# A change to a kernel

A Trainium2 kernel in Tile for eight cores. Each change is traced through the code before it is run; then its result is given, and at the end why.

## The inputs

From the reference program:

~~~python
D_MODEL = 1024
BATCH = 1
SEQ = 256
DEPTH = 1
GRID_W = 64
CTX_LEN = 256
N_HEADS = 8
N_KV_HEADS = 2
Q_PER_KV = N_HEADS // N_KV_HEADS
HEAD_DIM = 64
ATTN_WIDTH = N_HEADS * HEAD_DIM
KV_WIDTH = N_KV_HEADS * HEAD_DIM
WINDOW = 128
ATTN_BLOCK = 128
SGU_HEADS = 8
SGU_HEAD_DIM = 64
SGU_WIDTH = SGU_HEADS * SGU_HEAD_DIM
SGU_CHUNK = 128
MIX_WIDTH = ATTN_WIDTH + SGU_WIDTH
KV_START = ATTN_WIDTH
KV_END = ATTN_WIDTH + 2 * KV_WIDTH
IN_WIDTH = KV_END + 2 * SGU_WIDTH
N_EXPERTS = 32
TOP_K = 4
D_FF_EXPERT = 1024
SWIGLU_LIMIT = 7.0
SWIGLU_ALPHA = 1.702
MOE_BLOCK = 256
ROPE_THETA = 10000.0
EPS = 1e-6
N_MOD = 6
kernel_name = "hybrid_swa_sgu_moe_dit_block"
_drawn_inputs = setup_float32
def setup_float32(seed: int = 0) -> dict:
    key = jax.random.key(0)
    ks = jax.random.split(key, 27)
    f32 = jnp.float32
    def nrm(k, shape, scale):
        return jax.random.normal(k, shape, f32) * scale
    def gain(k, shape):
        return 1.0 + 0.02 * jax.random.normal(k, shape, f32)
    L = DEPTH
    return {
        "x": nrm(ks[0], (BATCH, SEQ, D_MODEL), 1.0),
        "c": nrm(ks[1], (BATCH, D_MODEL), 1.0),
        "ctx": nrm(ks[2], (BATCH, CTX_LEN, D_MODEL), 1.0),
        "c_ctx": nrm(ks[3], (D_MODEL,), 1.0),
        "w_ada": nrm(ks[4], (L, D_MODEL, N_MOD * D_MODEL), 0.5 * D_MODEL ** -0.5),
        "b_ada": nrm(ks[5], (L, N_MOD * D_MODEL), 0.02),
        "g_pre_mix": gain(ks[6], (L, D_MODEL)),
        "g_post_mix": gain(ks[7], (L, D_MODEL)),
        "g_pre_ffn": gain(ks[8], (L, D_MODEL)),
        "g_post_ffn": gain(ks[9], (L, D_MODEL)),
        "w_in": nrm(ks[10], (L, D_MODEL, IN_WIDTH), D_MODEL ** -0.5),
        "b_in": nrm(ks[11], (L, IN_WIDTH), 0.02),
        "attn_sink": nrm(ks[12], (L, N_HEADS), 0.5),
        "sgu_ln_g": gain(ks[13], (L, SGU_WIDTH)),
        "sgu_ln_b": nrm(ks[14], (L, SGU_WIDTH), 0.02),
        "sgu_w": nrm(ks[15], (L, SGU_HEADS, SGU_CHUNK, SGU_CHUNK), SGU_CHUNK ** -0.5),
        "sgu_b": gain(ks[16], (L, SGU_HEADS, SGU_CHUNK)),
        "g_attn_out": gain(ks[17], (L, ATTN_WIDTH)),
        "g_sgu_out": gain(ks[18], (L, SGU_WIDTH)),
        "w_out": nrm(ks[19], (L, MIX_WIDTH, D_MODEL), MIX_WIDTH ** -0.5),
        "b_out": nrm(ks[20], (L, D_MODEL), 0.02),
        "w_router": nrm(ks[21], (L, D_MODEL, N_EXPERTS), D_MODEL ** -0.5),
        "b_router": nrm(ks[22], (L, N_EXPERTS), 0.01),
        "w_gate_up": nrm(ks[23], (L, N_EXPERTS, D_MODEL, 2 * D_FF_EXPERT), D_MODEL ** -0.5),
        "b_gate_up": nrm(ks[24], (L, N_EXPERTS, 2 * D_FF_EXPERT), 0.02),
        "w_down": nrm(ks[25], (L, N_EXPERTS, D_FF_EXPERT, D_MODEL), D_FF_EXPERT ** -0.5),
        "b_down": nrm(ks[26], (L, N_EXPERTS, D_MODEL), 0.02),
    }
def setup_float32(seed=0):
    import zlib
    import numpy as np
    out = dict(_drawn_inputs(seed))
    spreads = {}
    factors = {'g_pre_mix': 3.45,
     'g_post_mix': 3.133,
     'g_post_ffn': 8.0,
     'attn_sink': 8.0,
     'sgu_ln_g': 5.034,
     'sgu_ln_b': 4.182,
     'sgu_b': 8.0,
     'g_attn_out': 6.46,
     'g_sgu_out': 4.519,
     'b_out': 4.286,
     'b_router': 3.298,
     'b_gate_up': 8.0,
     'b_down': 8.0}
    for name, (base, spread) in spreads.items():
        noise = np.random.default_rng([zlib.crc32(name.encode()), seed]).standard_normal(out[name].shape)
        drawn = base * np.exp(spread * noise) if base else spread * noise
        out[name] = jnp.asarray(drawn.astype(out[name].dtype))
    for name, factor in factors.items():
        out[name] = (out[name] * factor).astype(out[name].dtype)
    return out
def setup_inputs():
    return {k: jnp.asarray(v).astype(jnp.bfloat16) for k, v in setup_float32(0).items()}
~~~

## The kernel

This version passes the check below. Parts that the changes do not touch are left out, as marked.

~~~python
import numpy as np
import ml_dtypes
from contextlib import ExitStack
import concourse.bass as bass
import concourse.tile as tile
from concourse import mybir
BF = mybir.dt.bfloat16
F32 = mybir.dt.float32
F32R = mybir.dt.float32r
ACT = mybir.ActivationFunctionType
ALU = mybir.AluOpType
AX = mybir.AxisListType
ET = mybir.EngineType
PSUM = bass.MemoryType.PSUM
GROUPS = [list(range(8))]
# ... lines 16 to 52 left out
def bf_consts():
# ... lines 54 to 58 left out
    sel32 = (p[:, None] % 32 == p[None, :] % 32).astype(np.float32)
# ... lines 60 to 63 left out
def kernel(tc, ins, outs):
    nc = tc.nc
    out = outs[0]
    V, S, G, T = nc.vector, nc.scalar, nc.gpsimd, nc.tensor
# ... lines 68 to 71 left out
    with ExitStack() as es:
        cp = es.enter_context(tc.tile_pool(name="cp", bufs=1))
        wp = es.enter_context(tc.tile_pool(name="wp", bufs=1))
        es.enter_context(tc.manual_schedule(engines={ET.PE, ET.DVE, ET.Activation, ET.SP}))
        def wunit(name, dt=BF):
            return wp.tile([128, 4096 if dt is BF else 2048], dt, tag="w", bufs=NW, name=name)
        def W(shape, dt, name):
            return cp.tile(shape, dt, name=name)
# ... lines 80 to 82 left out
        nc.scalar.dma_start(crow[0:8, :], ins["c_ctx"][:].rearrange("(k p) -> k p", p=128))
        nc.scalar.dma_start(crow[8:16, :], ins["c"][0, :].rearrange("(k p) -> k p", p=128))
        S.activation(warm[:], warm[:], ACT.Tanh)
        wa_src = ins["w_ada"][0].rearrange("(k p) n -> p k n", p=128)
        wadaA = wunit("wadaA")[:, 0:2048].rearrange("p (k n) -> p k n", k=8)
        winst = []
        def wload(dst, src, depth=4):
            i = nc.sync.dma_start(dst, src)
            if len(winst) >= depth:
                tc.add_manual_dep(i.ins, winst[-depth].ins.name,
                                  mybir.DependencyInfo(mybir.DependencyClass.Sync, mybir.DependencyReason.DATA),
                                  reason="bound the loads in flight")
            winst.append(i)
        for m in range(2):
            wload(wadaA[:, 4 * m:4 * m + 4, :], wa_src[:, 4 * m:4 * m + 4, bass.ds(pid * 256, 256)], depth=3)
        xin = wunit("xin")[:].rearrange("p (t d) -> p t d", t=4)
        wload(xin[:, 0:2, :], ins["x"][0].rearrange("(t p) d -> p t d", p=128), depth=3)
        badar = W([1, 768], BF, "badar")
        nc.scalar.dma_start(badar[:, 0:256], ins["b_ada"][:, bass.ds(pid * 256, 256)])
        nc.scalar.dma_start(badar[:, 256:768], ins["b_ada"][:, bass.ds(2048 + pid * 512, 512)])
        vrow = W([1, 1953], BF, "vrow")
        nc.scalar.dma_start(vrow[:, 0:1792], ins["b_in"][:])
        rowsB = W([81, 128], BF, "rowsB")
        nc.scalar.dma_start(rowsB[0:8, :], ins["g_pre_mix"][0].rearrange("(q p) -> q p", p=128))
        win = wunit("win")[:, 0:2560].rearrange("p (k n) -> p k n", k=8)
        w_in = ins["w_in"][0].rearrange("(k p) n -> p k n", p=128)
        kvh = pid // 4
        offs = [pid * 64, 512 + kvh * 64, 640 + kvh * 64, 768 + pid * 64, 1280 + pid * 64]
        for i in range(5):
            wload(win[:, :, 64 * i:64 * i + 64], w_in[:, :, bass.ds(offs[i], 64)], depth=3)
        wload(xin[:, 2:4, :], ins["ctx"][0].rearrange("(t p) d -> p t d", p=128), depth=3)
# ... lines 114 to 117 left out
        rcb = W([32, 1285], BF, "rcb")
        nc.sync.dma_start(rcb[:], rc_d[:])
        wadaB = wunit("wadaB")[:].rearrange("p (k n) -> p k n", k=8)
        for m in range(4):
            wload(wadaB[:, 2 * m:2 * m + 2, :], wa_src[:, 2 * m:2 * m + 2, bass.ds(2048 + pid * 512, 512)], depth=3)
        mask = [bcst[:, 0:128], bcst[:, 128:256]]
        lstrict, iota, sel32b, bsel = (bcst[:, 128 * i:128 * i + 128] for i in (2, 3, 4, 5))
        identb = W([128, 128], BF, "identb")
        G.memset(identb[:], 1.0)
        G.affine_select(identb[:], identb[:], pattern=[[-1, 128]], compare_op=ALU.is_equal, fill=0.0, base=0, channel_multiplier=1)
        onesb = W([128, 512], BF, "onesb")
        V.memset(onesb[:], 1.0)
        hi4 = W([1, 4], BF, "hi4")
        V.memset(hi4[:], 0.0)
        V.memset(hi4[:, 0:2], 1.0)
        mh = W([128, 4], F32, "mh")
        V.memset(mh[:], -0.5)
        grow = W([32, 128], BF, "grow")
        V.memset(grow[:], 1.0)
        def gl_(dst, src):
            nc.gpsimd.dma_start(dst, src)
        gl_(vrow[:, 1792:1856], ins["sgu_ln_g"][:])
        gl_(vrow[:, 1856:1920], ins["sgu_ln_b"][:])
        gl_(vrow[:, 1920:1921], ins["attn_sink"][:])
        gl_(vrow[:, 1921:1953], ins["b_router"][:])
        wsg = W([128, 128], BF, "wsg")
# ... lines 144 to 147 left out
        colB = W([128, 81], F32, "colB")
        sel32 = W([128, 128], F32, "sel32")
        identf = W([128, 128], F32, "identf")
        bdn = W([4, 1024], BF, "bdn")
# ... lines 152 to 159 stand in the diff
        nc.sync.dma_start(grow[16:24, :], ins["g_pre_ffn"][0].rearrange("(j f) -> j f", f=128))
        nc.sync.dma_start(grow[24:32, :], ins["g_post_ffn"][0].rearrange("(j f) -> j f", f=128))
        nc.sync.dma_start(borow[:], ins["b_out"][0].rearrange("(j f) -> j f", f=256))
        nc.sync.dma_start(wrt[:], ins["w_router"][0].rearrange("(c p) e -> p c e", p=128))
        xv = ins["x"][0].rearrange("(t s i) d -> s t i d", t=2, s=8)
        for q in range(2):
            for half, off in ((0, 0), (64, 512)):
                for z in range(2):
                    r0 = off + 256 * q + 128 * z
                    wload(wov[q][half:half + 64, 2 * z:2 * z + 2, :],
                          ins["w_out"][0, r0:r0 + 128, :].rearrange("(h c) n -> c h n", c=64))
# ... lines 171 to 203 stand in the diff
                for k in range(8):
                    T.matmul(pmA[0:4, 0:256], cl[:, k, :], wadaA[:, k, :], start=False, stop=k == 7)
                V.tensor_copy(msA[:], pmA[0:4, 0:256])
                cc.remote_dma_broadcast_einops(mA_[:], msA[:], remote_sem=recv, repeat="R m (a f) -> S (R a) m f", sizes={"a": 2})
                cc.wait_inc(recv, 16, acquire=[mA_[:]])
            gl_(wsg[:], ins["sgu_w"][0, 0])
            gl_(rowsB[8:16, 0:64], ins["g_attn_out"][0].rearrange("(h c) -> h c", c=64))
# ... lines 211 to 390 stand in the diff
            gu = gl[:, :, 0:64]
            st = P_([128, 4], F32, "st")
            jk = P_([128, 64], BF, "jk")
# ... lines 394 to 405 stand in the diff
                for n in range(2):
# ... lines 407 to 414 stand in the diff
                mx = P_([128, 2], F32, "mx")
                nm = P_([128, 2], F32, "nm")
                Pm = [P_([128, 512], F32, f"P{n}") for n in range(2)]
                PT = [P_([128, 512], F32, f"PT{n}") for n in range(2)]
# ... lines 419 to 421 left out
                for n in range(2):
                    V.tensor_reduce(mx[:, n:n + 1], pss[n][:], axis=AX.X, op=ALU.max)
                    V.tensor_scalar(nm[:, n:n + 1], mx[:, n:n + 1], -0.125, nsink[:], op0=ALU.mult, op1=ALU.min)
                    S.activation(Pm[n][:], pss[n][:], ACT.Exp, bias=nm[:, n:n + 1], scale=0.125, accum_out=den[:, n:n + 1])
# ... lines 426 to 432 stand in the diff
                S.activation(den[:, 2 + n:3 + n], vb[:, 128:129], ACT.Exp, bias=nm[:, n:n + 1])
            ppt = [bank("ppt0"), bank("ppt1")]
# ... lines 435 to 460 stand in the diff
                m2 = P_([128, 2], F32, "m2")
                va = P_([128, 2], F32, "va")
                rv = P_([128, 2], F32, "rv")
                V.tensor_scalar_mul(mv[:], psa[:, 0:4], 1.0 / 512)
                V.tensor_mul(m2[:], mv[:, 0:2], mv[:, 0:2])
                V.tensor_sub(va[:], mv[:, 2:4], m2[:])
                V.tensor_scalar(va[:], va[:], 0.0, EPS, op0=ALU.max, op1=ALU.add)
                G.tensor_tensor(rv[:], va[:], mh[:, 0:2], op=ALU.pow)
                po = [bank("po0"), bank("po1")]
                def pv(n):
                    for j in range(4):
# ... lines 472 to 477 stand in the diff
                V.tensor_tensor(vn[:], vn[:], vb[:, 0:64].unsqueeze(1).to_broadcast([128, 2, 64]), op=ALU.mult)
                V.tensor_tensor(vn[:], vn[:], vb[:, 64:128].unsqueeze(1).to_broadcast([128, 2, 64]), op=ALU.add)
                pv(1)
                for n in range(2):
                    S.mul(osend[:, n, 0:64], po[n][:, 0:64], rd[:, n:n + 1])
                pmx = bank("pmx")
                T.matmul(pmx[:, 0:128], wsT[:], vn[:].rearrange("p t c -> p (t c)"), start=True, stop=True)
# ... lines 485 to 494 stand in the diff
                        o = 256 * (a % 2) + 128 * hf
                        T.matmul(pmod[a // 2][:, o:o + 128], modsel[:, 2 * a + hf, :], mod[:], start=True, stop=True)
                pbo = bank("pbo")
# ... lines 498 to 505 stand in the diff
                BO = P_([128, 512], F32, "BO")
                S.copy(BO[:], pbo[:])
                cc.wait_inc(recv, 16, acquire=[orecv[:]])
            gcat = colB[:, 8:16]
            pon = bank("pon")
            for h in range(8):
                T.transpose(pon[:, 32 * h:32 * h + 32], orecv[:, h, :], identf[0:32, 0:32])
# ... lines 513 to 518 left out
            onl = P_([128, 8, 32], BF, "onl")
            V.tensor_tensor(onT[:], pon[:, 0:256].rearrange("p (h t) -> p h t", h=8), gcat.unsqueeze(2).to_broadcast([128, 8, 32]), op=ALU.mult)
            V.tensor_copy(onh[:], onT[:])
            V.tensor_sub(onl[:], onT[:], onh[:])
            pmix = [bank("pmixa"), bank("pmixs")]
            pso = bank("pso")
            def mixmm(hl, w):
                for h in range(8):
                    for q in range(2):
                        for j in range(4):
                            T.matmul(pmix[q][32 * j:32 * j + 32, 0:256], w[64 * q:64 * q + 64, h, :],
# ... lines 530 to 545 stand in the diff
            sqj = P_([128, 256], F32, "sqj")
            def sumsq(src, name):
                s1 = P_([128, 1], F32, name + "s")
                V.scalar_tensor_tensor(sqj[:], src[:], 1.0, src[:], op0=ALU.mult, op1=ALU.mult, accum_out=s1[:])
                pr = bank(name + "p")
                return s1, pr
            def rnorm(s1, pr, name):
                T.matmul(pr[:, 0:1], sel32[:], s1[:], start=True, stop=True)
                s2 = P_([128, 1], F32, name + "m")
                V.tensor_scalar(s2[:], pr[:, 0:1], 1.0 / 1024, EPS, op0=ALU.mult, op1=ALU.add)
                r = P_([128, 1], F32, name + "r")
                G.tensor_tensor(r[:], s2[:], mh[:, 0:1], op=ALU.pow)
                return r
            mA = P_([128, 256], F32, "mA")
# ... lines 560 to 586 stand in the diff
                T.transpose(phT[:, 128 * h:128 * h + 128], xS[:, 128 * h:128 * h + 128], identf[:])
            r2 = rnorm(s1, pr, "n2")
            S.copy(hTh[:], phv)
            cbl = P_([32, 32], F32, "cbl")
            V.tensor_add(cbl[:], pcl[0:32, 0:32], vb[0:32, 129:161])
# ... lines 592 to 594 left out
            for i, w in enumerate((hTh, hTl)):
                for j in range(4):
                    for h in range(2):
                        T.matmul(plg[0:32, 0:32], w[:, h, 32 * j:32 * j + 32], wrt[:, 2 * j + h, :],
# ... lines 599 to 606 left out
            with tc.collective(replica_groups=GROUPS, shared_outs=[hall[:], gall_[:]], sems=1) as cc:
                (recv,) = cc.sems
                V.scalar_tensor_tensor(h2b[:], xS[:], r2[:], SH2[:], op0=ALU.mult, op1=ALU.add)
                for j in range(4):
                    cc.remote_dma_broadcast_einops(hall[:, :, 256 * j:256 * j + 256], h2b[32 * j:32 * j + 32, :], remote_sem=recv,
                                                   repeat="R (t i) f -> S (R i) t f", sizes={"t": 2})
                V.scalar_tensor_tensor(lg[:], plg[0:32, 0:32], r2[0:32, :], cbl[:], op0=ALU.mult, op1=ALU.add)
                V.max(v8[:], lg[:])
                V.tensor_scalar_mul(nv[:], v8[:, 0:1], -1.0)
                S.activation(ex[:], lg[:], ACT.Exp, bias=nv[:])
                V.scalar_tensor_tensor(gm[:], lg[:], v8[:, 3:4], ex[:], op0=ALU.is_ge, op1=ALU.mult, accum_out=gs[:])
                V.reciprocal(gs[:], gs[:])
# ... lines 619 to 624 stand in the diff
            def bank(name, dt=F32, n=512):
                return pw_.tile([128, n], dt, tag="b", bufs=4, name=name)
            def M_(shape, dt, name, bufs=1):
                return mp.tile(shape, dt, name=name, bufs=bufs)
# ... lines 629 to 639 left out
            T.matmul(pp0[:, 4:8], onesb[:, 0:128], mk[:, 0, :], start=True, stop=False)
# ... lines 641 to 646 left out
            for e in range(4):
                for t in range(2):
                    V.tensor_scalar(oh[:, t, e, :], iota, pos[:, t, e:e + 1], mkf[:, t, e:e + 1], op0=ALU.is_equal, op1=ALU.mult)
                    G.tensor_scalar(og[:, t, e, :], iota, pos[:, t, e:e + 1], go[:, t, e:e + 1], op0=ALU.is_equal, op1=ALU.mult)
            def gather(e):
                xg = M_([128, 8, C], BF, "xg", 2)
                for q in range(2):
# ... lines 654 to 658 left out
                    (V.tensor_copy if q == 0 else S.copy)(xg[:, 4 * q:4 * q + 4, :], pxg[:].rearrange("p (k n) -> p k n", k=4))
# ... lines 660 to 663 left out
            for e in range(4):
                act = M_([128, 8, C], BF, "act", 2)
                for q in range(4):
                    pgu = bank(f"pgu{e}{q}")
                    half, sub = q // 2, q % 2
                    for gu_ in range(2):
                        for f in range(2):
                            col = 256 * sub + 128 * f
                            o = 256 * gu_ + 128 * f
                            for k in range(8):
                                T.matmul(pgu[:, o:o + 128], wgu[e][2 * half + gu_][:, k, col:col + 128], xg[:, k, :], start=k == 0, stop=k == 7)
                    gc = M_([128, 2, C], F32, "gc", 2)
                    uc = M_([128, 2, C], F32, "uc", 2)
                    for f in range(2):
                        bc = 16 + 16 * e + 2 * q + f
                        V.tensor_scalar(gc[:, f, :], pgu[:, 128 * f:128 * f + 128], colB[:, bc:bc + 1], 7.0, op0=ALU.add, op1=ALU.min)
                        V.tensor_scalar(uc[:, f, :], pgu[:, 256 + 128 * f:256 + 128 * f + 128], colB[:, bc + 8:bc + 9], 7.0, op0=ALU.add, op1=ALU.min)
                    th = M_([128, 2, C], F32, "th", 2)
                    S.activation(th[:], gc[:], ACT.Tanh, scale=0.851)
                    V.tensor_scalar(uc[:], uc[:], -7.0, 1.0, op0=ALU.max, op1=ALU.add)
                    V.scalar_tensor_tensor(gc[:], gc[:], 0.5, uc[:], op0=ALU.mult, op1=ALU.mult)
                    V.scalar_tensor_tensor(act[:, 2 * q:2 * q + 2, :], th[:], 1.0, gc[:], op0=ALU.add, op1=ALU.mult)
                    if e == 0 and q == 1:
                        pgt = bank("pgt", BF, 1024)
                        for t in range(2):
                            T.transpose(pgt[0:4, 128 * t:128 * t + 128], gob[:, t, :], identb[:])
                        S.copy(gT[:], pgt[0:4, 0:256])
                        for ee in range(4):
                            pt = bank(f"psT{ee}", BF, 1024)
                            for t in range(2):
                                T.transpose(pt[:, 128 * t:128 * t + 128], og[:, t, ee, :], identb[:])
                            S.copy(sT[:, ee, :], pt[:, 0:256])
# ... lines 696 to 715 left out
            with tc.collective(replica_groups=GROUPS, shared_outs=[yr[:]], sems=1) as cc:
                (recv,) = cc.sems
                cc.remote_dma_broadcast_einops(yr[:], yb[:], remote_sem=recv, rearrange="R (S i) t f -> S (t i) R f")
                cc.wait_inc(recv, 16, acquire=[yr[:]])
# ... lines 720 to 743 left out
            with tc.collective(replica_groups=GROUPS, shared_outs=[oall[:]], sems=1) as cc:
                (recv,) = cc.sems
                cc.remote_dma_broadcast_einops(oall[:], fsend[:], remote_sem=recv, repeat="R (t i) f -> S (R i) t f", sizes={"t": 2})
                cc.wait_inc(recv, 16, acquire=[oall[:]])
            nc.sync.dma_start(out[0].rearrange("(t p) d -> p t d", p=128), oall[:])
~~~

## The check

Each version is built for the chip and then run in the instruction-level simulator with its race detector on. The run must end, and the outputs must be finite and agree with the reference within bounds. A version can fail by a data race, a semaphore race, a deadlock, NaN or inf, wrong values, a read of memory that it has not written, or a refusal by the build. The simulator fills memory that was never written with NaN and refuses most reads of bytes that still belong to an earlier tile. Tile gives a tile its slot at its first write; tiles of one tag take their slots in the order in which the code first writes them, while other ready work may be reordered; a deadlock over slots is found when the kernel is built.

## Change 1, to the kernel above

~~~diff
--- before.py
+++ after.py
@@ -152,8 +152,7 @@
         wrt = W([128, 8, 32], BF, "wrt")
         xown = W([32, 1024], BF, "xown")
         borow = W([4, 256], BF, "borow")
-        xT = [wunit("xT0", F32R)[:].rearrange("p (k n) -> p k n", k=4), wunit("xT1", F32R)[:].rearrange("p (k n) -> p k n", k=4)]
-        wsc = [wunit(f"wsc{i}", F32R)[:, 0:1920].rearrange("p (k n) -> p k n", k=3) for i in range(3)]
+        hh = [wunit(f"hh{m}")[:].rearrange("p (v k n) -> p v k n", v=2, k=8) for m in range(2)]
         wo = [wunit("wo0"), wunit("wo1")]
         wov = [w[:].rearrange("p (h n) -> p h n", h=4) for w in wo]
         nc.sync.dma_start(grow[0:8, :], ins["g_post_mix"][0].rearrange("(j f) -> j f", f=128))
@@ -171,33 +170,46 @@
         for t in range(2):
             nc.sync.dma_start(xown[16 * t:16 * t + 16, :], xv[bass.ds(pid, 1), t, :, :].rearrange("o i d -> (o i) d"))
         nc.sync.dma_start(bdn[:], ins["b_down"][0])
-        with tc.tile_pool(name="pp", bufs=1) as pp, \
-                tc.tile_pool(name="ps", bufs=1, space=PSUM) as ps:
-            def bank(name, dt=F32, n=512):
-                return ps.tile([128, n], dt, tag="b", bufs=7, name=name)
-            def P_(shape, dt, name):
-                return pp.tile(shape, dt, name=name)
+        pes = ExitStack()
+        pp = pes.enter_context(tc.tile_pool(name="pp", bufs=1))
+        def P_(shape, dt, name):
+            return pp.tile(shape, dt, name=name)
+        pj = P_([128, 2, 320], F32, "pj")
+        pjc = P_([128, 2, 128], F32, "pjc")
+        uvp = P_([128, 2, 192], F32, "uvp")
+        cbx = P_([128, 448], F32, "cbx")
+        cbc = cbx[:, 320:448]
+        rc = P_([32, 1285], F32, "rc")
+        cl = P_([128, 8, 4], BF, "cl")
+        rstd = P_([128, 4], F32, "rstd")
+        msB = P_([4, 512], F32, "msB")
+        mB_ = P_([32, 4, 128], F32, "mB_")
+        wsT = P_([128, 128], F32, "wsT")
+        jk2v = P_([128, 2, 64], F32, "jk2v")
+        vb = P_([128, 161], F32, "vb")
+        with tc.tile_pool(name="psA", bufs=1, space=PSUM) as ps:
+            def small(name, dt=F32, n=512):
+                return ps.tile([128, n], dt, tag="s", bufs=1, name=name)
             pdum = ps.tile([128, 512], F32, name="pdum")
             def keep_warm(n):
                 for _ in range(n):
                     T.matmul(pdum[:], onesb[:, 0:128], onesb[:], start=True, stop=True)
             keep_warm(5)
             V.tensor_copy(identf[:], identb[:])
-            pc = bank("pc", BF, 1024)
+            pc = small("pc", BF, 1024)
             T.transpose(pc[:, 0:16], crow[:], identb[0:16, 0:16])
-            keep_warm(4)
+            keep_warm(3)
             th_c = P_([128, 16], F32, "th_c")
             sg = P_([128, 16], F32, "sg")
             S.activation(th_c[:], pc[:, 0:16], ACT.Tanh, scale=0.5)
             V.tensor_scalar(sg[:], th_c[:], 0.5, 0.5, op0=ALU.mult, op1=ALU.add)
             V.tensor_mul(sg[:], sg[:], pc[:, 0:16])
-            cl = P_([128, 8, 4], BF, "cl")
             sgv = sg[:].rearrange("p (m k) -> p k m", m=2)
             V.tensor_copy(cl[:, :, 0:2], sgv)
             V.tensor_sub(cl[:, :, 2:4], sgv, cl[:, :, 0:2])
             msA = P_([4, 256], F32, "msA")
             mA_ = P_([16, 4, 128], F32, "mA_")
-            pmA = bank("pmA")
+            pmA = small("pmA")
             with tc.collective(replica_groups=GROUPS, shared_outs=[mA_[:]], sems=1) as cc:
                 (recv,) = cc.sems
                 T.matmul(pmA[0:4, 0:256], hi4[:], badar[:, 0:256], start=True, stop=False)
@@ -211,180 +223,182 @@
             gl_(rowsB[8:16, 64:128], ins["g_sgu_out"][0].rearrange("(h c) -> h c", c=64))
             gl_(rowsB[80:81, :], ins["sgu_b"][0])
             gl_(rowsB[16:80, :], ins["b_gate_up"][0].rearrange("e (c p) -> (e c) p", p=128))
-            pB = bank("pB", BF, 1024)
+            pB = small("pB", BF, 1024)
             T.transpose(pB[:, 0:8], rowsB[0:8, :], identb[0:8, 0:8])
             gpre = P_([128, 8], F32, "gpre")
             V.tensor_copy(gpre[:], pB[:, 0:8])
             sq = P_([128, 1024], BF, "sq")
             ss = P_([128, 4], F32, "ss")
             rst = P_([128, 4], F32, "rst")
-            rstd = P_([128, 4], F32, "rstd")
-            def xtrans(t):
-                pt = bank(f"pt{t}", BF, 1024)
-                for k in range(8):
-                    T.transpose(pt[:, 128 * k:128 * k + 128], xin[:, t, 128 * k:128 * k + 128], identb[:])
-                return pt
-            def xcopy(t, pt, eng):
-                for q in range(2):
-                    (V.tensor_copy if eng[q] == 0 else S.copy)(xT[q][:, :, 128 * t:128 * t + 128],
-                                                               pt[:, 512 * q:512 * q + 512].rearrange("p (k n) -> p k n", k=4))
+            xTb = P_([128, 8, 256], BF, "xTb")
+            def xtrans(m):
+                pt = ps.tile([128, 2048], BF, tag="x", bufs=2, name=f"pt{m}")
+                for t in range(2):
+                    for k in range(8):
+                        o = 1024 * t + 128 * k
+                        T.transpose(pt[:, o:o + 128], xin[:, 2 * m + t, 128 * k:128 * k + 128], identb[:])
+                return pt[:].rearrange("p (t k n) -> p t k n", t=2, k=8)
             def xsq(t):
                 S.activation(sq[:], xin[:, t, :], ACT.Square, accum_out=ss[:, t:t + 1])
             def rs_(t0):
                 V.tensor_scalar(rst[:, t0:t0 + 2], ss[:, t0:t0 + 2], 1.0 / 1024, EPS, op0=ALU.mult, op1=ALU.add)
                 G.tensor_tensor(rstd[:, t0:t0 + 2], rst[:, t0:t0 + 2], mh[:, 0:2], op=ALU.pow)
+            ptx = xtrans(0)
             for t in range(2):
-                pt = xtrans(t)
-                xcopy(t, pt, (0, 0))
+                for q in range(2):
+                    V.tensor_copy(xTb[:, 4 * q:4 * q + 4, 128 * t:128 * t + 128], ptx[:, t, 4 * q:4 * q + 4, :])
                 xsq(t)
             rs_(0)
-            rc = P_([32, 1285], F32, "rc")
             brow = P_([1, 320], BF, "brow")
             for i in range(5):
                 G.tensor_copy(brow[:, 64 * i:64 * i + 64], vrow[:, bass.ds(offs[i], 64)])
-            G.tensor_copy(rc[:], rcb[:])
             modsel = rc[:, 0:1024].rearrange("p (a n) -> p a n", a=8)
             cselx, cselc, onesr = rc[0:4, 1024:1152], rc[0:4, 1152:1280], rc[:, 1280:1281]
             sel4 = rc[:, 1281:1285]
             keep_warm(5)
-            pmT = bank("pmT")
+            pmT = small("pmT")
             pmv = pmT[:, 0:32].rearrange("p (m a k) -> p m a k", m=2, a=2)
             for m in range(2):
                 for hl in range(2):
                     T.matmul(pmT[:, 16 * m:16 * m + 16], mA_[:, 2 * hl + m, :], identf[0:16, 0:16], start=hl == 0, stop=hl == 1)
+            keep_warm(3)
             aS = P_([128, 2, 8], F32, "aS")
             sh4 = P_([128, 8, 4], BF, "sh4")
             for m in (1, 0):
                 V.scalar_tensor_tensor(aS[:, m, :], pmv[:, m, 1, :], 1.0, gpre[:], op0=ALU.add, op1=ALU.mult)
             shv = pmv[:, :, 0, :].rearrange("p m k -> p k m")
-            V.tensor_copy(sh4[:, :, 0:2], shv)
-            V.tensor_sub(sh4[:, :, 2:4], shv, sh4[:, :, 0:2])
-            pq = [bank("pq0"), bank("pq1")]
-            pqc = bank("pqc")
-            pc4 = bank("pc4")
+            pq = [ps.tile([128, 512], F32, name=f"pq{t}") for t in range(2)]
             c4 = P_([4, 320], F32, "c4")
-            cbx = P_([128, 448], F32, "cbx")
-            cbc = cbx[:, 320:448]
-            pj = P_([128, 2, 320], F32, "pj")
-            pjc = P_([128, 2, 128], F32, "pjc")
-            uvp = P_([128, 2, 192], F32, "uvp")
-            cbl2 = P_([128, 2, 64], F32, "cbl2")
-            jk2v = P_([128, 2, 64], F32, "jk2v")
-            ptc = {}
-            keep_warm(3)
+            def hl_x(k):
+                if k % 2:
+                    S.mul(hh[0][:, 0, k, :], xTb[:, k, :], aS[:, 1, k:k + 1])
+                else:
+                    V.tensor_scalar_mul(hh[0][:, 0, k, :], xTb[:, k, :], aS[:, 1, k:k + 1])
+                V.scalar_tensor_tensor(hh[0][:, 1, k, :], xTb[:, k, :], aS[:, 1, k:k + 1], hh[0][:, 0, k, :], op0=ALU.mult, op1=ALU.subtract)
+            def hl_c(k):
+                v = [hh[1][:, i, k, :].rearrange("p (t n) -> p t n", t=2) for i in range(2)]
+                S.mul(v[0], ptc[:, :, k, :], aS[:, 0, k:k + 1])
+                V.scalar_tensor_tensor(v[1], ptc[:, :, k, :], aS[:, 0, k:k + 1], v[0], op0=ALU.mult, op1=ALU.subtract)
+            def proj(m, k):
+                for t in range(2):
+                    o = pq[t][:, 0:320] if m == 0 else pq[t][:, 320:448]
+                    w = win[:, k, :] if m == 0 else win[:, k, 64:192]
+                    for v in range(2):
+                        T.matmul(o, hh[m][:, v, k, 128 * t:128 * t + 128], w, start=k == 0 and v == 0, stop=k == 7 and v == 1)
             for k in range(8):
-                T.matmul(pc4[0:4, 0:320], sh4[:, k, :], win[:, k, :], start=k == 0, stop=k == 7)
-            def xproj(k):
-                w = wsc[k // 3][:, k % 3, :]
-                for t in range(2):
-                    xk = xT[k // 4][:, k % 4, 128 * t:128 * t + 128]
-                    if k == 0:
-                        T.matmul(pq[t][:, 0:320], xk, w[:, 0:320], start=True, stop=False)
-                    T.matmul(pq[t][:, 0:128], xk, w[:, 512:640], start=False, stop=False)
-                    if k > 0:
-                        T.matmul(pq[t][:, 0:320], xk, w[:, 0:320], start=False, stop=k == 7)
-            for k in range(8):
-                w = wsc[k // 3][:, k % 3, :]
-                wf = w.bitcast(F32)
-                if k in (1, 2, 4, 5, 7):
-                    S.mul(w[:, 0:320], win[:, k, :], aS[:, 1, k:k + 1])
-                else:
-                    V.tensor_scalar_mul(w[:, 0:320], win[:, k, :], aS[:, 1, k:k + 1])
-                S.mul(w[:, 320:448], win[:, k, 64:192], aS[:, 0, k:k + 1])
-                V.scalar_tensor_tensor(w[:, 512:640], win[:, k, 0:128], aS[:, 1, k:k + 1], wf[:, 0:128], op0=ALU.mult, op1=ALU.subtract)
-                V.scalar_tensor_tensor(w[:, 448:512], win[:, k, 64:128], aS[:, 0, k:k + 1], wf[:, 320:384], op0=ALU.mult, op1=ALU.subtract)
-                if k == 1:
+                hl_x(k)
+                proj(0, k)
+                if k == 3:
+                    for t in (2, 3):
+                        xsq(t)
+                    V.tensor_copy(sh4[:, :, 0:2], shv)
+                    V.tensor_sub(sh4[:, :, 2:4], shv, sh4[:, :, 0:2])
+                    ptc = xtrans(1)
+                if k == 4:
+                    pc4 = small("pc4")
+                    for kk in range(8):
+                        T.matmul(pc4[0:4, 0:320], sh4[:, kk, :], win[:, kk, :], start=kk == 0, stop=kk == 7)
+                if k == 5:
                     S.copy(c4[:], pc4[0:4, 0:320])
-                xproj(k)
-                if k in (2, 3):
-                    ptc[k] = xtrans(k)
-                if k == 4:
-                    pcb = bank("pcb")
+                if k == 6:
+                    pcb = small("pcb")
                     T.matmul(pcb[:, 0:320], cselc, c4[:], start=True, stop=False)
                     T.matmul(pcb[:, 0:320], onesb[0:1, 0:128], brow[:], start=False, stop=True)
                     T.matmul(pcb[:, 320:448], cselx, c4[:, 64:192], start=True, stop=False)
                     T.matmul(pcb[:, 320:448], onesb[0:1, 0:128], brow[:, 64:192], start=False, stop=True)
-            for t in (2, 3):
-                xcopy(t, ptc[t], (0, 1))
-            S.copy(cbx[:], pcb[:, 0:448])
+            rs_(2)
+            G.tensor_copy(rc[:, 0:1024], rcb[:, 0:1024])
+            for k in range(8):
+                hl_c(k)
+                proj(1, k)
+                if k == 1:
+                    S.copy(cbx[:], pcb[:, 0:448])
+            pw = small("pw", BF, 1024)
+            T.transpose(pw[:, 0:128], wsg[:], identb[:])
+            T.transpose(pw[:, 128:209], rowsB[:], identb[0:81, 0:81])
             for t in range(2):
                 V.scalar_tensor_tensor(pj[:, t, 0:128], pq[t][:, 0:128], rstd[:, t:t + 1], cbx[:, 0:128], op0=ALU.mult, op1=ALU.add)
-            xsq(2)
+                S.mul(uvp[:, t, :], pq[t][:, 128:320], rstd[:, t:t + 1])
             for t in range(2):
-                S.mul(uvp[:, t, :], pq[t][:, 128:320], rstd[:, t:t + 1])
-            xsq(3)
-            pqcv = pqc[:, 0:384].rearrange("p (t n) -> p t n", t=2)
-            for t in range(2):
-                for k in range(8):
-                    T.matmul(pqcv[:, t, :], xT[k // 4][:, k % 4, 128 * (t + 2):128 * (t + 2) + 128], wsc[k // 3][:, k % 3, 320:512], start=k == 0, stop=k == 7)
-            uv = pj[:, :, 192:320]
-            G.tensor_tensor(uv, uvp[:, :, 64:192], cbx[:, 192:320].unsqueeze(1).to_broadcast([128, 2, 128]), op=ALU.add)
-            g1 = P_([128, 2, 128], F32, "g1")
-            gl = P_([128, 2, 128], F32, "gl")
-            G.tensor_tensor(g1[:], uv, uv, op=ALU.mult)
-            G.tensor_scalar(g1[:], g1[:], 0.044715, 1.0, op0=ALU.mult, op1=ALU.add)
-            G.tensor_tensor(g1[:], g1[:], uv, op=ALU.mult)
-            G.tensor_tensor(pj[:, :, 128:192], uvp[:, :, 0:64], cbx[:, 128:192].unsqueeze(1).to_broadcast([128, 2, 64]), op=ALU.add)
-            wgu, wdn = [], []
-            for e in range(4):
-                us = []
-                for c0 in (0, 1024, 512, 1536):
-                    t = wunit(f"gu{e}_{c0}")
-                    v = t[:].rearrange("p (k n) -> p k n", k=8)
-                    src = ins["w_gate_up"][0, e, :, c0:c0 + 512].rearrange("(k p) n -> p k n", p=128)
-                    st_ = 2
-                    for k in range(0, 8, st_):
-                        wload(v[:, k:k + st_, :], src[:, k:k + st_, :])
-                    us.append(v)
-                wgu.append(us)
-                ds_ = []
-                for q in range(2):
-                    t = wunit(f"dn{e}_{q}")
-                    v = t[:].rearrange("p (k n) -> p k n", k=4)
-                    src = ins["w_down"][0, e, 512 * q:512 * q + 512, :].rearrange("(k p) n -> p k n", p=128)
-                    st_ = 1
-                    for k in range(0, 4, st_):
-                        wload(v[:, k:k + st_, :], src[:, k:k + st_, :])
-                    ds_.append(v)
-                wdn.append(ds_)
+                V.scalar_tensor_tensor(pjc[:, t, :], pq[t][:, 320:448], rstd[:, 2 + t:3 + t], cbc[:], op0=ALU.mult, op1=ALU.add)
+            S.copy(wsT[:], pw[:, 0:128])
+            S.copy(colB[:], pw[:, 128:209])
+        wgu, wdn = [], []
+        for e in range(4):
+            us = []
+            for c0 in (0, 1024, 512, 1536):
+                t = wunit(f"gu{e}_{c0}")
+                v = t[:].rearrange("p (k n) -> p k n", k=8)
+                src = ins["w_gate_up"][0, e, :, c0:c0 + 512].rearrange("(k p) n -> p k n", p=128)
+                st_ = 2
+                for k in range(0, 8, st_):
+                    wload(v[:, k:k + st_, :], src[:, k:k + st_, :])
+                us.append(v)
+            wgu.append(us)
+            ds_ = []
+            for q in range(2):
+                t = wunit(f"dn{e}_{q}")
+                v = t[:].rearrange("p (k n) -> p k n", k=4)
+                src = ins["w_down"][0, e, 512 * q:512 * q + 512, :].rearrange("(k p) n -> p k n", p=128)
+                st_ = 1
+                for k in range(0, 4, st_):
+                    wload(v[:, k:k + st_, :], src[:, k:k + st_, :])
+                ds_.append(v)
+            wdn.append(ds_)
+        with tc.tile_pool(name="ps", bufs=1, space=PSUM) as ps:
+            def bank(name, dt=F32, n=512):
+                return ps.tile([128, n], dt, tag="b", bufs=7, name=name)
+            pdum = ps.tile([128, 512], F32, name="pdumb")
             COS, SIN = rope[:, 0], rope[:, 1]
             ra = P_([128, 2, 128], F32, "ra")
             rb = P_([128, 2, 128], F32, "rb")
+            uv = pj[:, :, 192:320]
+            g1 = P_([128, 2, 128], F32, "g1")
+            gl = P_([128, 2, 128], F32, "gl")
             for t in range(2):
-                V.tensor_tensor(ra[:, t, :].rearrange("p (g n) -> p g n", g=2), pj[:, t, 0:128].rearrange("p (g n) -> p g n", g=2),
-                                COS[:, t, :].unsqueeze(1).to_broadcast([128, 2, 64]), op=ALU.mult)
+                E_ = V if t == 0 else G
+                E_.tensor_tensor(ra[:, t, :].rearrange("p (g n) -> p g n", g=2), pj[:, t, 0:128].rearrange("p (g n) -> p g n", g=2),
+                                 COS[:, t, :].unsqueeze(1).to_broadcast([128, 2, 64]), op=ALU.mult)
                 xs = pj[:, t, 0:128].rearrange("p (g a s f) -> p g a s f", g=2, a=2, s=2)
                 bs = rb[:, t, :].rearrange("p (g a s f) -> p g a s f", g=2, a=2, s=2)
                 sn = SIN[:, t, :].rearrange("p (a s f) -> p a s f", a=2, s=2)
                 for s_ in range(2):
                     V.tensor_tensor(bs[:, :, :, s_, :], xs[:, :, :, 1 - s_, :],
                                     sn[:, :, s_, :].unsqueeze(1).to_broadcast([128, 2, 2, 16]), op=ALU.mult)
-                V.tensor_add(ra[:, t, :], ra[:, t, :], rb[:, t, :])
-            rs_(2)
+                V.tensor_tensor(ra[:, t, :], ra[:, t, :], rb[:, t, :], op=ALU.add)
+            G.tensor_tensor(uv, uvp[:, :, 64:192], cbx[:, 192:320].unsqueeze(1).to_broadcast([128, 2, 128]), op=ALU.add)
+            G.tensor_tensor(g1[:], uv, uv, op=ALU.mult)
+            G.tensor_scalar(g1[:], g1[:], 0.044715, 1.0, op0=ALU.mult, op1=ALU.add)
+            G.tensor_tensor(g1[:], g1[:], uv, op=ALU.mult)
+            G.tensor_tensor(pj[:, :, 128:192], uvp[:, :, 0:64], cbx[:, 128:192].unsqueeze(1).to_broadcast([128, 2, 64]), op=ALU.add)
+            pmB = bank("pmB")
             pqT = bank("pqT")
             pkT = bank("pkT")
             pvb = bank("pvb")
-            T.matmul(pvb[:, 0:161], onesb[0:1, 0:128], vrow[:, 1792:1953], start=True, stop=True)
-            vb = P_([128, 161], F32, "vb")
-            S.copy(vb[:], pvb[:, 0:161])
+            qT = P_([64, 256], F32, "qT")
+            kT = P_([64, 512], F32, "kT")
+            nsink = P_([128, 1], F32, "nsink")
+            with tc.collective(replica_groups=GROUPS, shared_outs=[mB_[:]], sems=1) as cc:
+                (recv,) = cc.sems
+                T.matmul(pvb[:, 0:161], onesb[0:1, 0:128], vrow[:, 1792:1953], start=True, stop=True)
+                T.matmul(pmB[0:4, :], hi4[:], badar[:, 256:768], start=True, stop=False)
+                for k in range(8):
+                    T.matmul(pmB[0:4, :], cl[:, k, :], wadaB[:, k, :], start=False, stop=k == 7)
+                S.copy(vb[:], pvb[:, 0:161])
+                S.copy(msB[:], pmB[0:4, :])
+                V.tensor_scalar_mul(nsink[:], vb[:, 128:129], -1.0)
+                cc.remote_dma_broadcast_einops(mB_[:], msB[:], remote_sem=recv, repeat="R m (a f) -> S (R a) m f", sizes={"a": 4})
+                cc.wait_inc(recv, 16, acquire=[mB_[:]])
             for t in range(2):
-                V.scalar_tensor_tensor(cbl2[:, t, :], pqcv[:, t, 128:192], rstd[:, 2 + t:3 + t], cbc[:, 0:64], op0=ALU.mult, op1=ALU.add)
-                V.scalar_tensor_tensor(pjc[:, t, 0:64], pqcv[:, t, 0:64], rstd[:, 2 + t:3 + t], cbl2[:, t, :], op0=ALU.mult, op1=ALU.add)
+                T.transpose(pkT[0:64, 256 + 128 * t:256 + 128 * t + 128], pjc[:, t, 0:64], identf[:])
             for t in range(2):
                 T.transpose(pqT[0:64, 128 * t:128 * t + 128], ra[:, t, 0:64], identf[:])
                 T.transpose(pkT[0:64, 128 * t:128 * t + 128], ra[:, t, 64:128], identf[:])
-            for t in range(2):
-                T.transpose(pkT[0:64, 256 + 128 * t:256 + 128 * t + 128], pjc[:, t, 0:64], identf[:])
-            qT = P_([64, 256], F32, "qT")
-            kT = P_([64, 512], F32, "kT")
+            S.copy(kT[:, 256:512], pkT[0:64, 256:512])
             S.copy(qT[:], pqT[0:64, 0:256])
-            S.copy(kT[:, 0:256], pkT[0:64, 0:256])
-            V.tensor_copy(kT[:, 256:512], pkT[0:64, 256:512])
-            for t in range(2):
-                V.scalar_tensor_tensor(pjc[:, t, 64:128], pqcv[:, t, 64:128], rstd[:, 2 + t:3 + t], cbc[:, 64:128], op0=ALU.mult, op1=ALU.add)
-            nsink = P_([128, 1], F32, "nsink")
+            V.tensor_copy(kT[:, 0:256], pkT[0:64, 0:256])
+            keep_warm(2)
             S.activation(g1[:], g1[:], ACT.Tanh, scale=0.7978845608028654)
-            V.tensor_scalar_mul(nsink[:], vb[:, 128:129], -1.0)
             V.tensor_scalar(g1[:], g1[:], 0.5, 0.5, op0=ALU.mult, op1=ALU.add)
             V.tensor_mul(gl[:], g1[:], uv)
             gv = gl[:, :, 64:128]
@@ -394,12 +408,6 @@
             osend = P_([128, 2, 128], F32, "osend")
             orecv = P_([32, 8, 128], F32, "orecv")
             sall = P_([32, 128], F32, "sall")
-            msB = P_([4, 512], F32, "msB")
-            mB_ = P_([32, 4, 128], F32, "mB_")
-            pmB = bank("pmB")
-            def modB(ks):
-                for k in ks:
-                    T.matmul(pmB[0:4, :], cl[:, k, :], wadaB[:, k, :], start=False, stop=k == 7)
             with tc.collective(replica_groups=GROUPS, shared_outs=[sall[:]], sems=1) as cc:
                 (recv,) = cc.sems
                 pss = [bank("pss0"), bank("pss1")]
@@ -407,8 +415,7 @@
                     T.matmul(pss[n][:], qT[:, 128 * n:128 * n + 128], kT[:], start=True, stop=False)
                     mo = 128 if n == 0 else 0
                     T.matmul(pss[n][:, mo:mo + 128], identb[:], mask[n], start=False, stop=True)
-                T.matmul(pmB[0:4, :], hi4[:], badar[:, 256:768], start=True, stop=False)
-                modB((0, 1, 2))
+                keep_warm(4)
                 for t in range(2):
                     S.activation(jk[:], gv[:, t, :], ACT.Copy, accum_out=st[:, t:t + 1])
                     V.scalar_tensor_tensor(jk2v[:, t, :], gv[:, t, :], 1.0, gv[:, t, :], op0=ALU.mult, op1=ALU.mult, accum_out=st[:, 2 + t:3 + t])
@@ -426,7 +433,7 @@
                     if n == 0:
                         T.transpose(pst[0:4, 0:128], st[:], identf[:])
                         S.copy(st4[:], pst[0:4, 0:128])
-                        modB((3, 4))
+                        keep_warm(2)
                 cc.remote_dma_broadcast_einops(sall[:], st4[:], remote_sem=recv, repeat="R p f -> S (R p) f")
                 cc.wait_inc(recv, 16, acquire=[sall[:]])
             for n in range(2):
@@ -435,26 +442,15 @@
             for j in range(4):
                 T.transpose(ppt[0][:, 128 * j:128 * j + 128], Pm[0][:, 128 * j:128 * j + 128], identf[:])
             V.tensor_copy(PT[0][:], ppt[0][:])
-            modB((5, 6, 7))
+            keep_warm(2)
             for j in range(4):
                 T.transpose(ppt[1][:, 128 * j:128 * j + 128], Pm[1][:, 128 * j:128 * j + 128], identf[:])
             S.copy(PT[1][:], ppt[1][:])
-            with tc.collective(replica_groups=GROUPS, shared_outs=[mB_[:]], sems=1) as cc:
-                (recv,) = cc.sems
-                V.tensor_copy(msB[:], pmB[0:4, :])
-                cc.remote_dma_broadcast_einops(mB_[:], msB[:], remote_sem=recv, repeat="R m (a f) -> S (R a) m f", sizes={"a": 4})
-                cc.wait_inc(recv, 16, acquire=[mB_[:]])
             with tc.collective(replica_groups=GROUPS, shared_outs=[orecv[:]], sems=1) as cc:
                 (recv,) = cc.sems
-                pw = bank("pw", BF, 1024)
-                T.transpose(pw[:, 0:128], wsg[:], identb[:])
-                T.transpose(pw[:, 128:209], rowsB[:], identb[0:81, 0:81])
                 rd = P_([128, 2], F32, "rd")
                 V.tensor_add(rd[:], den[:, 0:2], den[:, 2:4])
                 V.reciprocal(rd[:], rd[:])
-                wsT = P_([128, 128], F32, "wsT")
-                S.copy(wsT[:], pw[:, 0:128])
-                S.copy(colB[:], pw[:, 128:209])
                 psa = bank("psa")
                 T.matmul(psa[:, 0:4], sall[:], sel4, start=True, stop=True)
                 mv = P_([128, 4], F32, "mv")
@@ -472,6 +468,10 @@
                         vv = pj[:, j, 128:192] if j < 2 else pjc[:, j - 2, 64:128]
                         T.matmul(po[n][:, 0:64], PT[n][:, 128 * j:128 * j + 128], vv, start=j == 0, stop=j == 3)
                 pv(0)
+                mod = P_([32, 128], F32, "mod")
+                V.tensor_add(mod[:], mB_[:, 1, :], mB_[:, 3, :])
+                V.scalar_tensor_tensor(mod[:], mod[:], onesr, grow[:], op0=ALU.add, op1=ALU.mult)
+                V.tensor_copy(sel32[:], sel32b)
                 vn = P_([128, 2, 64], F32, "vn")
                 for t in range(2):
                     V.tensor_scalar(vn[:, t, :], gv[:, t, :], mv[:, t:t + 1], rv[:, t:t + 1], op0=ALU.subtract, op1=ALU.mult)
@@ -485,10 +485,6 @@
                 V.scalar_tensor_tensor(osend[:, :, 64:128], pmx[:, 0:128].rearrange("p (t c) -> p t c", t=2), colB[:, 80:81], gu,
                                        op0=ALU.add, op1=ALU.mult)
                 cc.remote_dma_broadcast_einops(orecv[:], osend[:], remote_sem=recv, rearrange="R (S i) t f -> S (t i) R f")
-                mod = P_([32, 128], F32, "mod")
-                V.tensor_add(mod[:], mB_[:, 1, :], mB_[:, 3, :])
-                V.scalar_tensor_tensor(mod[:], mod[:], onesr, grow[:], op0=ALU.add, op1=ALU.mult)
-                V.tensor_copy(sel32[:], sel32b)
                 pmod = [bank("pmod0"), bank("pmod1")]
                 def modrow(a):
                     for hf in range(2):
@@ -498,8 +494,8 @@
                 T.matmul(pbo[:, 0:256], bsel[0:4, :], borow[:], start=True, stop=True)
                 for j in range(4):
                     T.matmul(pbo[32 * j:32 * j + 32, 256:512], identb[0:32, 0:32], xown[:, 256 * j:256 * j + 256], start=True, stop=True, tile_position=(0, 32 * j))
-                for a in range(4):
-                    modrow(a)
+                modrow(0)
+                modrow(1)
                 A1 = P_([128, 256], F32, "A1")
                 SH2 = P_([128, 256], F32, "SH2")
                 SC2 = P_([128, 256], F32, "SC2")
@@ -530,16 +526,32 @@
                                      wov[h // 4][64 * q:64 * q + 64, h % 4, 256 * j:256 * j + 256],
                                      start=(h == 0 and hl == 0), stop=(h == 7 and hl == 1), tile_position=(64 * q, 32 * j))
             mixmm(0, onh)
+            mixmm(1, onl)
+            ps2 = bank("ps2")
+            for hl in range(2):
+                T.matmul(ps2[:, 0:32], mB_[:, 2 * hl + 1, :], identf[0:32, 0:32], start=hl == 0, stop=hl == 1)
+            s2h = P_([128, 8, 32], BF, "s2h")
+            s2l = P_([128, 8, 32], BF, "s2l")
+            s2f = P_([128, 8], F32, "s2f")
+            V.tensor_copy(s2f[:], ps2[:, 8:16])
+            s2v = s2f[:].unsqueeze(2).to_broadcast([128, 8, 32])
+            V.tensor_copy(s2h[:], s2v)
+            V.tensor_sub(s2l[:], s2v, s2h[:])
+            pcl = bank("pcl")
+            for i in range(16):
+                w = s2h if i < 8 else s2l
+                T.matmul(pcl[0:32, 0:32], w[:, i % 8, :], wrt[:, i % 8, :], start=i == 0, stop=i == 15)
             T.matmul(pso[:, 0:2], sel32[0:32, :], so[:], start=True, stop=True)
             sob = P_([128, 2], F32, "sob")
             V.tensor_scalar(sob[:], pso[:, 0:2], 1.0 / 512, EPS, op0=ALU.mult, op1=ALU.add)
             ro = P_([128, 2], F32, "ro")
             G.tensor_tensor(ro[:], sob[:], mh[:, 0:2], op=ALU.pow)
+            modrow(2)
+            modrow(3)
             S.copy(A1[:], pmod[0][:, 0:256])
             S.copy(SH2[:], pmod[0][:, 256:512])
             S.copy(SC2[:], pmod[1][:, 0:256])
             S.copy(A2[:], pmod[1][:, 256:512])
-            mixmm(1, onl)
             mix = P_([128, 256], F32, "mix")
             V.scalar_tensor_tensor(mix[:], pmix[0][:, 0:256], ro[:, 0:1], BO[:, 0:256], op0=ALU.mult, op1=ALU.add)
             V.scalar_tensor_tensor(mix[:], pmix[1][:, 0:256], ro[:, 1:2], mix[:], op0=ALU.mult, op1=ALU.add)
@@ -560,27 +572,12 @@
             s1, pr = sumsq(mix, "n1")
             V.tensor_mul(mA[:], mix[:], A1[:])
             r1 = rnorm(s1, pr, "n1")
-            ps2 = bank("ps2")
-            for hl in range(2):
-                T.matmul(ps2[:, 0:32], mB_[:, 2 * hl + 1, :], identf[0:32, 0:32], start=hl == 0, stop=hl == 1)
-            s2h = P_([128, 8, 32], BF, "s2h")
-            s2l = P_([128, 8, 32], BF, "s2l")
-            s2f = P_([128, 8], F32, "s2f")
-            V.tensor_copy(s2f[:], ps2[:, 8:16])
-            s2v = s2f[:].unsqueeze(2).to_broadcast([128, 8, 32])
-            V.tensor_copy(s2h[:], s2v)
-            V.tensor_sub(s2l[:], s2v, s2h[:])
-            pcl = bank("pcl")
-            for i in range(16):
-                w = s2h if i < 8 else s2l
-                T.matmul(pcl[0:32, 0:32], w[:, i % 8, :], wrt[:, i % 8, :], start=i == 0, stop=i == 15)
             V.scalar_tensor_tensor(xmid[:], mA[:], r1[:], BO[:, 256:512], op0=ALU.mult, op1=ALU.add)
             xS = P_([128, 256], F32, "xS")
             phT = bank("phT")
             hTh = P_([128, 2, 128], BF, "hTh")
             hTl = P_([128, 2, 128], BF, "hTl")
             phv = phT[:, 0:256].rearrange("p (h t) -> p h t", h=2)
-            keep_warm(3)
             V.tensor_mul(xS[:], xmid[:], SC2[:])
             s1, pr = sumsq(xmid, "n2")
             for h in range(2):
@@ -619,6 +616,7 @@
                 V.tensor_scalar_mul(gsend[:], gm[:], gs[:])
                 cc.remote_dma_broadcast_einops(gall_[:], gsend[:], remote_sem=recv, repeat="R (t i) f -> S (R i) t f", sizes={"t": 2})
                 cc.wait_inc(recv, 80, acquire=[hall[:], gall_[:]])
+        pes.close()
         with tc.tile_pool(name="mp", bufs=1) as mp, \
                 tc.tile_pool(name="py", bufs=1, space=PSUM) as py, \
                 tc.tile_pool(name="pw", bufs=1, space=PSUM) as pw_:
~~~

### Trace

1. The hunks in order.
- Hunk 1 replaces the F32R units `xT0`, `xT1`, `wsc0..2` (tag "w") by two BF units `hh0`, `hh1`, viewed as [128, 2, 8, 256].
- Hunk 2 opens `pp` on `pes`, hoists tiles (`rc`, `cl`, `rstd`, `wsT`, `vb`, `msB`, `mB_` and others) and opens a PSUM pool `psA` with tag "s" (`small`, one slot) and `pdum`.
- Hunk 3 rewrites the projection: tag "x" with two slots, tiles `pq0` and `pq1`, the split operands `hh`, and new places for `pc4`, `pcb` and the copy into `rc`. It closes `psA`, moves the gu/dn loads, opens `ps`, and moves the `mB_` collective to before the scores.
- Hunks 4 to 8 drop `modB`, use `keep_warm`, and move `pw` and `mod`.
- Hunks 9 and 10 move two `modrow` calls, `mixmm(1, onl)` and the `ps2`/`pcl` block earlier.
- Hunk 11 adds `pes.close()`.

2. Does `psA` fit PSUM? `pdum` is 512 fp32, 2 KiB, one bank. Tag "s" is one slot of 2 KiB, one bank. Tag "x" is [128, 2048] BF, 4 KiB, two banks, times two slots gives four. `pq0` and `pq1` take two. The sum is 8 of 8 banks. The later pool holds 7 + 1 = 8 and opens after `psA` closes. Space holds.

3. Can the single "s" slot deadlock? First writes run `pc`, `pmA`, `pB`, `pmT`, `pc4`, `pcb`, `pw`.
- `pc` is last read by `V.tensor_mul(sg[:], sg[:], pc[:, 0:16])`, before `pmA`. `pmA` is read into `msA`, and `pB` into `gpre`, each before the next first write.
- `pmT` is read for `aS` before the loop and for `sh4` at k == 3. `pc4` is first written at k == 4, after both.
- `pc4` is copied to `c4` at k == 5; `pcb` begins at k == 6; `cbx` is copied at k == 1 of the second loop; `pw` comes after that loop.

Every last reader stands earlier in its engine's order than anything depending on the next writer, so no cycle appears.

4. Are the accumulation groups in `pq` intact? For m = 0, `proj(0, 0)` starts columns 0:320 with v == 0, k = 3 only adds, and k = 7 with v == 1 stops. `proj(1, 0)` then starts columns 320:448 in the same bank. By the Trainium skill's PSUM page, that first matmul clears bits for the bank and leaves data alone. The x group has already received its last add, so columns 0:320 keep their sums. In `pcb`, columns 0:320 likewise finish before 320:448 start.

5. Are the new operands legal and written? `hl_x(k)` writes `hh[0][:, 0, k, :]` and then the residual in v = 1; `proj(0, k)` reads both halves. At k = 0, 3 and 7 the slices are 256 wide and t selects 0:128 or 128:256. `xTb` is filled for both t and both q before the loop. `hl_c` reads `ptc`, produced at k == 3, with one PSUM tensor input and one SBUF input on VectorE. That meets the one-PSUM-input rule. Matmul operands are BF on both sides, and outputs are 320 or 128 wide inside a bank.

6. Who writes `rc`? The removed line was `G.tensor_copy(rc[:], rcb[:])`, which filled all 1285 columns. The only replacement is `G.tensor_copy(rc[:, 0:1024], rcb[:, 0:1024])`, placed after the first k loop. The views over the rest are still `cselx, cselc, onesr = rc[0:4, 1024:1152], rc[0:4, 1152:1280], rc[:, 1280:1281]` and `sel4 = rc[:, 1281:1285]`. Does any other line write columns 1024:1285 of `rc`? The DMA `nc.sync.dma_start(rcb[:], rc_d[:])` fills `rcb`, a different BF tile in `cp`. The hoisted `rc = P_([32, 1285], F32, "rc")` only names a tile.

7. Could an unseen line fill it? `rc` is created in the added lines of hunk 2, and everything from there to the first read is printed: the diff, plus the context for `pmA` and the `gl_` loads. No line among them writes `rc`. The left-out pieces in the later part stand after that first read, so they cannot serve it.

8. The first reader is at k == 6 of the first loop: `T.matmul(pcb[:, 0:320], cselc, c4[:], start=True, stop=False)`. It reads `rc[0:4, 1152:1280]`. At that point nothing has written those columns of `rc`: the partial GpSimd copy is later in program order and covers other columns. The next matmul but one reads `cselx`, columns 1024:1152, equally unwritten. Whether the tile even has a slot at that read is unclear, but in either case the bytes carry no value of this tile. Later, `psa` reads `sel4` and `mod` reads `onesr`, with the same defect. If the read were let through, NaN would run from `pcb` to `cbx`, `pj` and the output.

9. Remaining places: slots of tag "w". Before the expert units there are `wadaA`, `xin`, `win`, `wadaB`, `wo0`, `wo1`, `hh0`, `hh1`; formerly there were five in place of the last two. The count NW is left out. The last use of `wadaB` is the `pmB` loop, which waits on no gu unit, so SP waiting for that slot closes no cycle.

10. The `mB_` collective. `msB` is written by `S.copy(msB[:], pmB[0:4, :])` before the broadcast, `cc.wait_inc(recv, 16, acquire=[mB_[:]])` precedes every reader of `mB_`, and the old block is wholly removed, so one wait answers one broadcast. `nsink` is written inside it from `vb`, which `S.copy(vb[:], pvb[:, 0:161])` fills. `keep_warm` picks up the rebound `pdum` of the second pool.

11. Moved blocks late on. `s2h` and `pcl` need `mB_`, `identf` and `wrt`, all filled earlier. `modrow(2)` and `modrow(3)` fill `pmod[1]` ahead of `S.copy(SC2[:], ...)` and `S.copy(A2[:], ...)`. `wsT` and `colB` are copied from `pw` before `psA` closes. `modsel` lies in columns 0:1024 of `rc`, which are written.

12. Weighing. The arithmetic split, the banks and the moved collective hold on the printed lines. The constants in columns 1024:1285 of `rc` have lost their writer, and the matmul with `cselc` reads them on every schedule. The forecast is a read of never-written memory at that matmul. NaN in an output is the weaker alternative name for the same fault, and a refusal at build time over a tile read before its first write is the next.

Verdict before the run: it reads memory that it has not written, or goes out of bounds (chance of passing: 3 in 100).

### Result

The version read memory that it had not written, or went out of bounds.

~~~text
concourse.bass_interp.WorkerFailure: Worker process crashed during simulation: 1 (exit code 1), 2 (exit code 1), 3 (exit code 1), 4 (exit code 1), 5 (exit code 1), 6 (exit code 1), 7 (exit code 1), 8 (exit code 1)
Worker 1 raised RuntimeError: Attempt to read data for sbuf tensor rc_200 (id: 43) accessed memory that's uninitialized
(The other workers' errors are in this exception's `raised`, and on stderr.)
~~~

## Trying a fix

Steps 6 and 8 found this fault: the `rc_200` in worker 1's message is `rc`, whose columns 1024:1285 lost their writer before `cselc` is read. A repair can copy those columns from `rcb` ahead of the first k loop, leaving the 0:1024 copy late.

~~~diff
--- before.py
+++ after.py
@@ -253,4 +253,5 @@
             for i in range(5):
                 G.tensor_copy(brow[:, 64 * i:64 * i + 64], vrow[:, bass.ds(offs[i], 64)])
+            G.tensor_copy(rc[:, 1024:1285], rcb[:, 1024:1285])
             modsel = rc[:, 0:1024].rearrange("p (a n) -> p a n", a=8)
             cselx, cselc, onesr = rc[0:4, 1024:1152], rc[0:4, 1152:1280], rc[:, 1280:1281]
~~~

The two copies cover columns 0:1024 and 1024:1285, all 1285 of them, and the new one precedes `cselc`, `cselx`, `onesr` and `sel4`. It needs only the loaded `rcb`, adds no tile and closes no wait cycle. The remaining risk is a second fault behind the first, in the moved `mB_` collective, the seven slots of tag "b" or the left-out lines. The printed order shows none, so a pass is likely. Chance of passing: 86 in 100.

The patched version passed the check.

The patched version passed, which confirms that the missing columns were the fault and that no second one stood behind it in this check; it was not run on a chip. The added copy cures the fault: it supplies data and keeps the 0:1024 copy late, where the change put it. Its cost is one more GpSimd copy ahead of the first k loop. No hunk was tested alone, so none is proven singly.

## Why change 1 failed

The deciding rule is the check's own: a read by a plain `T.matmul` of SBUF bytes that no instruction has written is refused. Before the change, `G.tensor_copy(rc[:], rcb[:])` protected every view of `rc`, because it filled the whole tile ahead of the first matmul that reads a selector.

A chip would be harmed too, as the code settles (not run): the constants of columns 1024:1285 never reach `rc`, so the products that read them would use leftover bytes.

The trace in hindsight. The real cause was reached: steps 6 to 8 found it, and the pass of the patched version confirms them.

Step 1 is false. "Hunk 11 adds `pes.close()`" is wrong: the diff has 13 hunks and the thirteenth adds it. "Hunks 9 and 10 move two `modrow` calls, `mixmm(1, onl)` and the `ps2`/`pcl` block earlier" is wrong too: the `mixmm` call moves within hunk 11, the `ps2`/`pcl` block moves from hunk 12 to hunk 11, and two of the `modrow` calls are moved later, from hunk 10 to hunk 11. Hunk 9 only removes the `mod` lines that hunk 8 adds earlier. None of this affects the verdict.

Step 9 rests on the unseen `NW`. The patched version settles that the PSUM slots, the "w" units and the moved collective pass the check.

To carry over. When a change narrows a whole-tile copy to some columns or moves it, list every view of that tile and check that each view's columns still have a writer ahead of their first read.
